# A change to a kernel

A Trainium2 kernel in raw Bass. Each change is traced through the code before it is run; then its result is given, and at the end why.

## The inputs

From the reference program:

~~~python
D_MODEL = 1024
BATCH = 1
SEQ = 256
DEPTH = 2
GRID_W = 64
HEAD_DIM = 128
ATTN_WIDTH = D_MODEL
N_HEADS = ATTN_WIDTH // HEAD_DIM
N_KV_HEADS = 2
GROUP = N_HEADS // N_KV_HEADS
KV_WIDTH = N_KV_HEADS * HEAD_DIM
Q_BLOCK = 128
ROPE_THETA = 10000.0
ROPE_HALF = HEAD_DIM // 2
POOL_WINDOWS = (2, 4, 8, 16)
N_POOL_GROUPS = 4
POOL_WIDTH = D_MODEL // 2
POOL_GROUP_DIM = POOL_WIDTH // N_POOL_GROUPS
IN_COLS = ATTN_WIDTH + 2 * KV_WIDTH + POOL_WIDTH + 2 * D_MODEL
N_PEER_HEADS = 8
PEER_QUERY_DIM = 512
SUBKEY_DIM = PEER_QUERY_DIM // 2
N_KEYS = 128
N_EXPERTS = N_KEYS * N_KEYS
PEER_TOPK = 16
TOKEN_BLOCK = 128
N_ADA = 6
EPS = 1e-6
CTX_LEN = 256
N_HEADS_2 = 16
HEAD_DIM_2 = D_MODEL // N_HEADS_2
D_FF = 2816
N_MIXERS = 2
NA_KH_MAX = 8
NA_KW = 16
NA_QC = 16
NA_KBW = 2 * NA_KW
CONV_W = 3
ROPE_BASE = 10000.0
N_MOD = 9
N_NA_LAYERS = (DEPTH + N_MIXERS - 1) // N_MIXERS
N_CONV_LAYERS = DEPTH // N_MIXERS
DN_ALPHA = (2.0 * DEPTH) ** 0.25
LN_EPS = 1e-6
def setup_inputs(seed=0):
    out = dict(first_inputs(seed))
    for name, value in second_inputs(seed + 1).items():
        if name != "x":
            out[name + "_2"] = value
    return out
def setup_inputs(seed=0):
    import zlib
    import numpy as np
    out = dict(_drawn_inputs(seed))
    spreads = {}
    factors = {'ada_b': 3.935,
     'norm_mix_w': 3.745,
     'q_norm_w': 8.0,
     'k_norm_w': 8.0,
     'pool_scale': 4.09,
     'norm_ffn_w': 2.795,
     'ctx_2': 200.0,
     'ada_b_2': 4.44,
     'na_rpb_2': 64.0,
     'c_ctx_2': 8.0}
    for name, (base, spread) in spreads.items():
        noise = np.random.default_rng([zlib.crc32(name.encode()), seed]).standard_normal(out[name].shape)
        drawn = base * np.exp(spread * noise) if base else spread * noise
        out[name] = jnp.asarray(drawn.astype(out[name].dtype))
    for name, factor in factors.items():
        out[name] = (out[name] * factor).astype(out[name].dtype)
    return out
~~~

## The kernel

This version passes the check below. Parts that the changes do not touch are left out, as marked.

~~~python
from collections import namedtuple
import numpy as np
import concourse.bass as bass
from concourse import mybir
from concourse.alu_op_type import AluOpType as ALU
F32 = mybir.dt.float32
F32R = mybir.dt.float32r
U32 = mybir.dt.uint32
ACT = mybir.ActivationFunctionType
AX = mybir.AxisListType
P = 128
D = 1024
KT = D // P
T = 256
TT = T // P
DEPTH = 2
GRID_W = 64
# ... lines 18 to 22 left out
PEER_HEADS, TOPK, KEYS = 8, 16, 128
LISTS = 2 * PEER_HEADS
QK_HEADS = HEADS + KV_HEADS
HEADS2, HEAD_DIM2 = 16, 64
FF_TILES = 22
ROWS = T // GRID_W
NA_KW = 16
# ... lines 30 to 121 left out
    at, out = 0, {}
# ... lines 123 to 129 left out
    at, out = 0, {}
# ... lines 131 to 142 left out
        self.at = {}
    def __call__(self, name, k=1):
        self.at[name] = self.at.get(name, 0) + k
        return self.at[name]
def build(nc, ctx, stream, columns, tables, x_in, ctx_in, rpb, h_spill, out):
    stages, ring, _ = plan()
    place = {(st.name, k): q for q, (st, k) in ring.items()}
    made = operands_made()
# ... lines 151 to 154 left out
    def sem(name):
        return ctx.enter_context(nc.semaphore(name))
    X = sb("X", [P, KT, T])
    XH = sb("XH", [P, KT, T], F32R)
    XL = sb("XL", [P, KT, T], F32R)
# ... lines 160 to 163 left out
    side = sb("side", [P, 3072])
# ... lines 165 to 169 left out
    HOT = BATCH * P
# ... lines 171 to 173 left out
    HS = side[:, 5 * HOT:5 * HOT + 2 * T].rearrange("p (n w) -> p n w", w=T)
    arena_at = -(-nc.sbuf_base // 32) * 32
    arena = sb("arena", [P, T * KEYS])
# ... lines 177 to 179 left out
    ident = sb("ident", [P, P])
    iota = sb("iota", [P, P])
    mean_d = sb("mean_d", [P, P])
    head_pick = sb("head_pick", [P, 2 * QK_HEADS - 1])
    eps = sb("eps", [P, 1])
    cs = sb("cs", [P, 3, KT])
    mod1 = sb("mod1", [P, DEPTH, 48])
    mod2 = sb("mod2", [P, DEPTH, 72, 2])
    mod2_flat = mod2[:, :, :, :].rearrange("p l n c -> p (l n c)")
    scale = sb("scale", [P, KT])
    coef = sb("coef", [P, 2, KT])
    view_coef = sb("view_coef", [P, 2, KT])
    routed = sb("routed", [P, 3, T])
    rows = sb("rows", [P, 2 * KT * P // 4])
    GROUPS, GROUP = 4, 32
# ... lines 195 to 201 stand in the diff
    def tiles(at, n, w=T):
        return arena[:, at:at + n * w].rearrange("p (n w) -> p n w", w=w)
    def spread(view, n):
        return view.unsqueeze(1).broadcast_to([P, n, view.shape[-1]])
    def column(name, k=0, n=1):
        at = col_at[name][0]
        return cols[:, at + k:at + k + n]
    gates = arena[:, :].rearrange("p (t j) -> p t j", j=KEYS)
    PROJ, SQ, QW, ROT, ROPED, RMS = 0, 8192, 10752, 13312, 15872, 18432
# ... lines 211 to 214 left out
    MODUL, ATTNO = 12288, 8192
# ... lines 216 to 221 left out
    QT, KTL, VT, KTC, VTC, TMP, VNAT = 16384, 18432, 20480, 22528, 24576, 26624, 28672
    ZSQ = VNAT
# ... lines 224 to 249 left out
    tables_loaded = sem("tables_loaded")
# ... lines 251 to 255 left out
    block_turned = sem("block_turned")
    block_placed = sem("block_placed")
    mod_ready = sem("mod_ready")
# ... lines 259 to 268 stand in the diff
    centred = sem("centred")
    act_fn = sem("act_fn")
    ah_ready = sem("ah_ready")
# ... lines 272 to 274 left out
    space_free = sem("space_free")
# ... lines 276 to 294 left out
    sum_copied = [sem(f"sum_copied{i}") for i in range(TT)]
# ... lines 296 to 303 left out
    onehots_ready = sem("onehots_ready")
    unweighted_ready = sem("unweighted_ready")
    weighted_ready = sem("weighted_ready")
# ... lines 307 to 312 stand in the diff
    gate_banks_free = sem("gate_banks_free")
    evacuated = sem("evacuated")
    view_step = sem("view_step")
    view_ready = sem("view_ready")
# ... lines 317 to 320 left out
    SLOTS = 4
    BATCHES = T // BATCH
    block = ctx.enter_context(nc.Block())
# ... lines 324 to 329 stand in the diff
    @block.sync
    def _(sp):
        seen = Seen()
# ... lines 333 to 341 left out
        sp.dma_start(ident[:, :], tables[:, tab_at["ident"][0]:tab_at["ident"][0] + P]).then_inc(prepared, 16)
        sp.dma_start(iota[:, :], tables[:, tab_at["iota"][0]:tab_at["iota"][0] + P]).then_inc(prepared, 16)
        sp.dma_start(X[:, :, :], x_in).then_inc(x_loaded, 16)
        def load_h(l, j):
            sp.dma_start(HV[:, j % 4, :], h_spill[j, :, :]).then_inc(h_loaded[j % 4], 16)
        def load_values(l):
            st = stages[f"expert_v.{l}"]
            sp.wait_ge(onehots_free, 2 + BATCHES * (l + 1))
            for j in range(8):
                if j >= 4:
                    sp.wait_ge(gate_done, KEYS * l + j - 3)
                sp.wait_ge(h_stored[j % 2], 16 * (KEYS // 2 * l + j // 2 + 1))
                load_h(l, j)
                load(st.q + j)
            for n in range(2):
                sp.wait_ge(h_stored[n], 16 * KEYS // 2 * (l + 1))
            with sp.Fori(0, KEYS // 4 - 2) as i:
                for b in range(4):
                    sp.wait_ge(gate_done, KEYS * l + 8 + b - 3 + 4 * i)
# ... lines 361 to 397 left out
        for k in range(0, KT, 2):
            sp.wait_ge(x_done, KT * DEPTH + k + 2)
            sp.dma_start(out[:, k:k + 2, :], X[:, k:k + 2, :]).then_inc(stored, 16)
        sp.wait_ge(stored, 16 * KT // 2)
    @block.gpsimd
    def _(pool):
        pool.memset(mean_d[:, :], 1.0 / D).then_inc(constants_set, 1)
        pool.memset(eps[:, :], EPS).then_inc(constants_set, 1)
# ... lines 406 to 411 left out
        for l in range(DEPTH):
            if l:
                pool.wait_ge(space_free, l)
            pool.dma_start(A(TAB1, 2 * T + P + POOL_GROUPS * T),
                           tables[:, at1:at1 + 2 * T + P + POOL_GROUPS * T]).then_inc(tables_loaded, 16)
            U = stages[f"expert_u.{l}"]
# ... lines 418 to 423 stand in the diff
        for qb in range(TT):
            for r2 in range(2):
                row = 2 * qb + r2
# ... lines 427 to 433 stand in the diff
            pool.wait_ge(view_coef_ready, n + 1)
            for k in range(KT):
                pool.wait_ge(view_step, KT * n + k + 1)
                pool.tensor_scalar(X[:, k, :], X[:, k, :], view_coef[:, 1, k:k + 1], None, ALU.add)\
                    .then_inc(view_ready, 1)
    @block.scalar
    def _(act):
        seen = Seen()
        steps = Steps()
        raws = {}
        def hi(st, k, i=0, per=0):
            s, q = st.s + k, place[st.name, k]
            for half in range(2):
# ... lines 447 to 450 left out
                act.activation(wh[:, n % 4, :], raw[:, q % 4, HALF * half:HALF * (half + 1)],
                               ACT.Copy).then_inc(hi_ready, 1)
# ... lines 453 to 460 left out
            def step(k, i, per):
                hi(st, k + 1, i, per)
                take(k, i, per)
# ... lines 464 to 482 left out
        def to_arena(at, func=ACT.Copy, scale=1.0):
# ... lines 484 to 487 left out
        def pairs(st, nin, func, hooks=None, then=None, opened=False):
# ... lines 489 to 492 left out
            def first(j, i, body):
# ... lines 494 to 525 left out
        def operand(ks, source, shift=None, pair=first_pair):
            for k in ks:
                act.wait_ge(m_ready, seen("m_ready"))
                if shift is None:
                    act.activation(pair[0][:, k, :], source[:, k, :], ACT.Copy).then_inc(xh_ready, 1)
                else:
                    act.activation(pair[0][:, k, :], source[:, k, :], ACT.Identity, bias=shift(k)).then_inc(xh_ready, 1)
        def squares(view, sq, semaphore, name):
            for k in range(KT):
                if name is not None:
                    act.wait_ge(semaphore, seen(name))
                act.activation(A(sq + k * T, T), view[:, k, :], ACT.Square).then_inc(squares_ready, 1)
        def root(bank, dst):
            act.wait_ge(stat_ready, seen("stat_ready"))
# ... lines 540 to 554 stand in the diff
                act.activation(token_sums[:, 0, HALF * half:HALF * (half + 1)], banks[half][:, :],
                               ACT.Copy).then_inc(sum_copied[0], 1)
        act.wait_ge(prepared, 48)
        act.wait_ge(constants_set, 5)
        for k, name in enumerate(("c", "c_2", "c_ctx")):
            last = act.activation(cs[:, k, :], column(name, 0, KT), ACT.Silu)
# ... lines 561 to 564 left out
        act.activation(vectors[:, :, 2], cs[:, 0, :], ACT.Copy).then_inc(silu_ready, 1)
        def copy_block(n, used):
            act.wait_ge(raw_used, used)
            act.activation(rows[:, (n % 2) * BLOCK:(n % 2 + 1) * BLOCK], banks[6 + n % 2][:, 0:BLOCK],
                           ACT.Copy).then_inc(block_copied, 1)
        def place_block(n, nv, dst):
# ... lines 571 to 573 left out
            act.activation(dst.rearrange("p (g f v) -> p g f v", f=2, v=nv), turned[:, :, :, row:row + nv],
                           ACT.Copy).then_inc(block_placed, 1)
# ... lines 576 to 579 left out
        rms = A(RMS, T)
        modul = tiles(MODUL, KT)
# ... lines 582 to 587 left out
        hi(stages["w_in.0"], 0)
        hi(stages["w_in.0"], 1)
        act.wait_ge(x_loaded, 16)
# ... lines 591 to 597 stand in the diff
            act.wait_ge(group_free, 2 + st.g + QK_HEADS)
            act.activation(tiles(SQ, QK_HEADS), tiles(PROJ, QK_HEADS), ACT.Square).then_inc(head_squares, 1)
            product(st, to_arena(PROJ), 12, 14)
            act.wait_ge(v_transposed, seen("v_transposed"))
            act.activation(A(VN, 512), banks[7][:, :], ACT.Copy).then_inc(v_ready, 1)
            act.wait_ge(head_sums, l + 1)
            act.activation(arena[0:QK_HEADS, RMS:RMS + T], banks[6][0:QK_HEADS, 0:T], ACT.Sqrt,
                           bias=eps[0:QK_HEADS, 0:1]).then_inc(head_rms, 1)
# ... lines 606 to 608 left out
            def exps(h):
# ... lines 610 to 612 left out
                for qb in range(TT):
                    if hh >= 2:
                        act.wait_ge(transposed, hh - 1)
                    act.activation(A(PR + (h % 2) * 512 + qb * T, T), banks[(0, 1, 4, 5)[h % 4]][:, qb * T:(qb + 1) * T],
                                   ACT.Exp, bias=small[:, o + 2 + qb:o + 3 + qb], scale=softmax_scale,
                                   accum_out=small[:, o + 4 + qb:o + 5 + qb]).then_inc(exp_done, 1)
            exps(0)
            exps(1)
            for h in range(HEADS):
# ... lines 622 to 625 left out
                act.activation(A(PT + (h % 2) * 512, 512), banks[2 + h % 2][:, :], ACT.Copy).then_inc(pt_copied, 1)
# ... lines 627 to 629 left out
                act.activation(XH[:, h, :], banks[6 + h % 2][:, 0:T], ACT.Copy).then_inc(xh_ready, 1)
# ... lines 631 to 639 left out
            operand(range(KT), modul)
            def square_tile(k, bank, released):
                act.wait_ge(group_free, released)
                act.activation(arena[:, bass.ds(SQ + k * T, T)].unsqueeze(1), X[:, bass.ds(k, 1), :],
# ... lines 644 to 650 stand in the diff
            for c in range(4):
                if c == 3:
                    hi(U, 0)
                for tt in range(TT):
                    if tt == 0:
# ... lines 656 to 658 left out
                    act.activation(A(SCORES + tt * LISTS * KEYS + c * 512, 512), banks[6 + tt][:, :],
                                   ACT.Copy).then_inc(route_evacuated, 1)
            def row_highs(j, i=0):
                act.wait_ge(gate_done, KEYS * l + j + 1 + 4 * i)
                if j >= 2:
                    act.wait_ge(halves_free, SLOTS + 2 * (V.s + j - 2 + 1) + 8 * i)
                act.activation(AH[:, j % 2, :], AP_[:, j % 2, :], ACT.Copy).then_inc(row_high, 1)
            first, first_block = l * BATCHES, 6 + BLOCKS_PER_LAYER * l
            used = stages[MIXED_ADA[l][0]].r
            for u in range(KEYS):
# ... lines 669 to 674 left out
                if 0 <= b < BATCHES:
                    act.wait_ge(unweighted_ready, first + b + 1)
                    act.wait_ge(onehots_free, first + b + 1)
# ... lines 678 to 683 left out
                if l or u >= 2:
                    act.wait_ge(h_stored[u % 2], 16 * (KEYS // 2 * l + u // 2))
                act.activation(HS[:, u % 2, :], banks[4 + (U.g + u) % 2][:, 0:T], ACT.Gelu).then_inc(group_free, 1)
                b = u - GATES_FROM - 2
                if 0 <= b < BATCHES:
                    act.wait_ge(onehots_free, 2 + first + b + 1)
                    act.activation(A(b * HOT, HOT), banks[b % 2][:, :], ACT.Copy).then_inc(gate_banks_free, 1)
# ... lines 691 to 694 left out
                if n is not None:
                    place_block(first_block + n, *block_home(first_block + n))
                if u in EXP_AT:
                    act.wait_ge(top_shifted, seen("top_shifted"))
                    w = A(CHOICES + 384 * EXP_AT.index(u) + 256, P)
# ... lines 700 to 712 stand in the diff
            hi(stages["ffn.0.0" if l else "w_in.1"], 1)
        ctx_tiles, modul, rms = tiles(CTX, KT), tiles(TMP, KT), A(RMS2, T)
        def shift_of(l, base, side):
            return lambda k: mod2[:, l, base + k:base + k + 1, side]
        shift = lambda k: coef[:, 1, k:k + 1]
        def stream_root(bank, updates):
            if updates:
                act.wait_ge(view_ready, 1 + KT * updates)
            root(bank, rms)
        def layer_norm(updates, func=ACT.Silu):
# ... lines 723 to 732 stand in the diff
            hooks[6 + n] = lambda n=n: operand((2 * n, 2 * n + 1), modul, shift_of(0, 0, 0), second_pair)
        pairs(stages["ffn.0.0"], 2, ACT.Silu, hooks, then=stages["ffn.0.0.x"], opened=True)
        def context_squares():
            seen("stat_ready")
            squares(ctx_tiles, ZSQ, centred, "centred")
# ... lines 738 to 755 left out
        def values(kts):
            for kt in kts:
                for c in range(2):
                    act.wait_ge(v_transposed, seen("v_transposed"))
                    act.activation(A(VNAT + kt * D + c * 512, 512), banks[6 + c][:, :], ACT.Copy).then_inc(v_ready, 1)
# ... lines 761 to 765 left out
        def exps2(h):
# ... lines 767 to 769 left out
            for qb in range(TT):
                if h >= 2:
                    act.wait_ge(transposed, DEPTH * HEADS + 2 * (h - 1))
                act.activation(A(PR2 + (h % 2) * 1024 + qb * 512, 512), banks[4 * (h % 2) + qb][:, :], ACT.Exp,
                               bias=small[:, o + 2 + qb:o + 3 + qb], scale=1.0,
# ... lines 775 to 819 left out
    def _(dve):
        seen = Seen()
        steps = Steps()
        tt_op = dve.tensor_tensor
        MUL, ADD, SUB = ALU.mult, ALU.add, ALU.subtract
        def step(ins):
            ins.then_inc(dve_step, steps.one())
        def settle():
            dve.wait_ge(dve_step, steps.n)
        def lo(st, k, i=0, per=0):
            s, q = st.s + k, place[st.name, k]
            for half in range(2):
                n = 2 * s + half
                dve.wait_ge(hi_ready, n + 1 + 2 * per * i)
                tt_op(wl[:, n % 4, :], raw[:, q % 4, HALF * half:HALF * (half + 1)], wh[:, n % 4, :].bitcast(F32),
                      SUB).then_inc(lo_ready, 1)
# ... lines 836 to 868 left out
        def pairs(st, nin, combine, hooks=None, then=None, opened=False):
# ... lines 870 to 873 left out
            def first(j, i, body):
# ... lines 875 to 917 left out
        def rest(ks, source, shift=None, pair=first_pair):
            for k in ks:
                dve.wait_ge(xh_ready, seen("xh_ready"))
                high = pair[0][:, k, :].bitcast(F32)
                if shift is None:
                    tt_op(pair[1][:, k, :], source[:, k, :], high, SUB).then_inc(xl_ready, 1)
                else:
                    dve.scalar_tensor_tensor(pair[1][:, k, :], source[:, k, :], shift(k), high, ADD,
                                             SUB).then_inc(xl_ready, 1)
        def scaled(ks, src, dst, factor, over=None):
            for k in ks:
# ... lines 929 to 932 left out
                ins.then_inc(m_ready, 1)
        def operand(src, dst, factor, shift, over=None, pair=first_pair):
            scaled((0, 1), src, dst, factor, over)
            for k in range(KT):
                rest((k,), dst, shift, pair)
                if k + 2 < KT:
                    scaled((k + 2,), src, dst, factor, over)
        def invert(rms):
# ... lines 941 to 951 stand in the diff
            if weight is not None:
                step(tt_op(dst, dst, weight, MUL))
                settle()
        def add_bias(l, which, placed):
            dve.wait_ge(block_placed, placed)
            if which == 1:
                step(tt_op(mod1[:, l, :], mod1[:, l, :], column(f"ada_b.{l}", 0, 48), ADD))
# ... lines 959 to 962 left out
        def stream_sum(factor, view, semaphore):
# ... lines 964 to 967 left out
            for k in range(KT):
                if k % 2 == 0:
                    dve.wait_ge(sum_turned, seen("sum_turned"))
                dve.scalar_tensor_tensor(view[:, k, :], turned_sum(k), factor(k), view[:, k, :], MUL,
                                         ADD).then_inc(semaphore, 1)
# ... lines 973 to 978 stand in the diff
            if l == 0:
                add_bias(0, 1, 6)
            shift1, scale1, gate1 = (lambda k, a=a: mod1[:, l, a + k:a + k + 1] for a in (0, 8, 16))
            shift2, _, _ = (lambda k, a=a: mod1[:, l, a + k:a + k + 1] for a in (24, 32, 40))
            modul = tiles(MODUL, KT)
            factor = lambda k: scale[:, k:k + 1]
            if l == 0:
# ... lines 986 to 993 stand in the diff
            dve.wait_ge(tables_loaded, 16 * (l + 1))
            dve.tensor_scalar(A(QW, 8 * T), A(PROJ, 8 * T), column(f"q_norm.{l}"), None, MUL).then_inc(weighted, 1)
            dve.tensor_scalar(A(QW + 8 * T, 2 * T), A(PROJ + 8 * T, 2 * T), column(f"k_norm.{l}"), None,
                              MUL).then_inc(weighted, 1)
# ... lines 998 to 1004 left out
            dve.reciprocal(inverse, inverse).then_inc(head_inverse, 1)
            product(st, None, 16, 17)
            for c in range(5):
                dve.wait_ge(swapped, seen("swapped"))
                tt_op(tiles(SQ + 512 * c, 2), banks[TURN_BANKS[c]][:, :].rearrange("p (n w) -> p n w", w=T),
                      spread(sin1, 2), MUL).then_inc(turned_used, 1)
# ... lines 1011 to 1024 left out
            for c in range(5):
                dve.wait_ge(inverse_spread, 5 * l + c + 1)
                tt_op(A(ROPED + 512 * c, 512), A(ROT + 512 * c, 512), banks[TURN_BANKS[c]][:, :],
                      MUL).then_inc(roped, 1)
# ... lines 1029 to 1063 left out
            for h in range(HEADS):
# ... lines 1065 to 1068 left out
                dve.wait_ge(xh_ready, seen("xh_ready"))
                tt_op(XL[:, h, :], banks[6 + h % 2][:, 0:T], XH[:, h, :].bitcast(F32), SUB).then_inc(xl_ready, 1)
# ... lines 1071 to 1073 left out
            for g in range(POOL_GROUPS):
                dve.tensor_scalar(modul[:, g, :], banks[g // 2][:, (g % 2) * T:(g % 2 + 1) * T],
                                  column(f"pool_scale.{l}", g), None, MUL).then_inc(m_ready, 1)
# ... lines 1077 to 1089 left out
            for b in range(4):
# ... lines 1091 to 1093 left out
                for k in (2 * b, 2 * b + 1):
                    tt_op(modul[:, k, :], tiles(ATTNO, KT)[:, k, :], A(PROJ + (24 + k) * T, T), ADD)\
                        .then_inc(m_ready, 1)
                if b:
                    rest((2 * b - 2, 2 * b - 1), modul)
            rest((KT - 2, KT - 1), modul)
            product(stages[f"w_out.{l}"], residual(lambda k: mod1[:, l, bass.ds(16 + k, 1)]),
# ... lines 1101 to 1108 stand in the diff
            fed = [1]
            def feed():
                lo(U, fed[0])
                fed[0] += 1
            for tt in range(TT):
                RI, RJ, RW = (CHOICES + 384 * tt + P * n for n in range(3))
                scores = tiles(SCORES + tt * LISTS * KEYS, LISTS, KEYS)
# ... lines 1116 to 1200 left out
            for tt in range(TT):
# ... lines 1202 to 1207 left out
                tt_op(w3, w3, small[:, 8:16].unsqueeze(2).broadcast_to([P, PEER_HEADS, TOPK]),
                      MUL).then_inc(choices_ready, 1)
                dve.wait_ge(choices_ready, TT * l + tt + 1)
# ... lines 1211 to 1223 left out
            first = l * BATCHES
            keys = spread(iota[:, :], BATCH)
            for b in range(BATCHES):
                feed()
                if b or l:
                    dve.wait_ge(weighted_ready, first + b)
                tt_op(batch(unweighted), keys, over_tokens(0, b), ALU.is_equal).then_inc(unweighted_ready, 1)
                dve.wait_ge(onehots_free, first + b + 1)
# ... lines 1232 to 1234 left out
            def gated(j, i=0, more=0):
                dve.wait_ge(h_loaded[j % 4], 16 * (KEYS // 4 * l + j // 4 + 1) + 16 * i)
                tt_op(AP_[:, j % 2, :].unsqueeze(2), HV[:, j % 4, :].unsqueeze(2),
                      gates[:, :, bass.ds(j + more, 1)], MUL).then_inc(gate_done, 1)
            def row_lows(j, i=0):
                dve.wait_ge(row_high, KEYS * l + j + 1 + 4 * i)
                if j >= 2:
                    dve.wait_ge(halves_free, SLOTS + 2 * (V.s + j - 2 + 1) + 8 * i)
                tt_op(AL[:, j % 2, :], AP_[:, j % 2, :], AH[:, j % 2, :].bitcast(F32), SUB).then_inc(row_ready, 1)
            if l == 0:
                add_bias(1, 1, 12)
                scale_plus_one(scale[:, :], mod1[:, 1, 8:16], column("norm_mix.1", 0, KT))
# ... lines 1247 to 1252 stand in the diff
            row_lows(0)
            gated(1)
# ... lines 1255 to 1290 stand in the diff
                dve.memset(view_coef[:, 1, :], 0.0).then_inc(view_coef_ready, 1)
            else:
                dve.tensor_scalar(view_coef[:, 1, :], column(bias, 0, KT), ALPHA, None, MUL)\
                    .then_inc(view_coef_ready, 1)
            settle()
        def residual_factor(l, base, side, res):
            step(dve.tensor_scalar(scale[:, :], modulation(l, base, 2, side), res, None, MUL))
            settle()
        def centre(view, tile_wise=True):
            dve.wait_ge(stat_ready, seen("stat_ready"))
            for k in range(KT):
                tt_op(view[:, k, :], view[:, k, :], banks[6][:, 0:T], SUB).then_inc(centred, 1)
            seen("stat_ready")
        def update_view(ks):
            for k in ks:
                dve.scalar_tensor_tensor(X[:, k, :], X[:, k, :], view_coef[:, 0, k:k + 1], rms, MUL, MUL)\
# ... lines 1307 to 1316 stand in the diff
        def pieces(at, src, over, shift, pair):
            out = {}
            for n in range(5):
                def piece(n=n):
                    if n:
                        rest((2 * n - 2, 2 * n - 1), modul, shift, pair)
# ... lines 1323 to 1336 left out
        dve.wait_ge(view_ready, 1)
# ... lines 1338 to 1352 left out
        dve.wait_ge(view_ready, 1 + KT)
# ... lines 1354 to 1373 left out
        def rope2(at, cos, sin, c, n):
# ... lines 1375 to 1378 left out
            tt_op(x, banks[c][:, :].rearrange("p (n w) -> p n w", w=T), spread(sin, 2), MUL).then_inc(turned_used, 1)
            dve.wait_ge(turned_used, 5 * DEPTH + n + 1)
            tt_op(x, x, tiles(TMP, 2), ADD).then_inc(roped, 1)
            dve.wait_ge(roped, 5 * DEPTH + n + 1)
# ... lines 1383 to 1390 left out
        def maxes2(h):
            o = (h % 2) * 8
            for qb in range(TT):
                bank = banks[4 * (h % 2) + qb]
                dve.wait_ge(scores_ready, DEPTH * HEADS + 2 * h + qb + 1)
                step(tt_op(bank[:, 0:T], bank[:, 0:T], A(BIAS + (qb * HEADS2 + h) * T, T), ADD))
            for qb in range(TT):
                dve.wait_ge(dve_step, steps.n - 1)
                step(dve.reduce_max(small[:, o + qb:o + qb + 1], banks[4 * (h % 2) + qb][:, :], AX.X))
            settle()
            dve.tensor_scalar(small[:, o + 2:o + 4], small[:, o:o + 2], -1.0, None, MUL).then_inc(negmax_ready, 1)
        def normalise2(h):
            o = (h % 2) * 8
            dve.wait_ge(exp_done, 2 * (DEPTH * HEADS + h + 1))
            step(dve.reciprocal(small[:, o + 6:o + 8], small[:, o + 4:o + 6]))
            settle()
            for qb in range(TT):
                p = A(PR2 + (h % 2) * 1024 + qb * 512, 512)
                dve.tensor_scalar(p, p, small[:, o + 6 + qb:o + 7 + qb], None, MUL).then_inc(probs_ready, 1)
        maxes2(0)
# ... lines 1411 to 1423 stand in the diff
        def coefficients(l, which, next_l, next_base):
            name = (f"ln_g.{l}.{which}", f"ln_b.{l}.{which}")
            operand_coefficients(next_l, next_base, 0, *name)
            stream_coefficients(*name)
# ... lines 1428 to 1436 stand in the diff
                if after is not None:
                    dve.wait_ge(view_ready, 1 + KT * updates)
# ... lines 1439 to 1442 left out
            dve.wait_ge(view_ready, 1 + KT * updates)
# ... lines 1444 to 1462 left out
        def convolve(k):
# ... lines 1464 to 1472 left out
            tt_op(modul[:, k, :], conv[:, k, :], b_gate[:, k, :], MUL).then_inc(m_ready, 1)
# ... lines 1474 to 1476 left out
        rest((0, 1, 2, 3, 4, 5), modul)
        convolve(KT - 1)
        rest((6, 7), modul)
        dve.wait_ge(view_ready, 1 + 5 * KT)
        residual_factor(1, 24, 0, 1.0)
        coefficients(1, 1, 1, 48)
        product(stages["conv_o"], residual(lambda k: scale[:, bass.ds(k, 1)]), then=stages["ffn.1.1"])
# ... lines 1484 to 1492 stand in the diff
        acts = [0]
        pe.sem_inc(halves_free, SLOTS)
        pe.sem_inc(onehots_free, 2)
        pe.sem_inc(group_free, 2)
        pe.sem_inc(gate_banks_free, 2)
        def three(out, n, a, b, moving_h, moving_l, start, stop, check=False):
            pe.matmul(out, wh[:, n % 4, a:b], moving_h, start=start, stop=False, skip_group_check=check)
            pe.matmul(out, wh[:, n % 4, a:b], moving_l, start=False, stop=False, skip_group_check=check)
            return pe.matmul(out, wl[:, n % 4, a:b], moving_h, start=False, stop=stop, skip_group_check=check)
        def tile(st, k, i, per, out, pair):
            awaited = st.name in made and k == 0 and per == 0
            for half in range(2):
                n = 2 * (st.s + k) + half
                pe.wait_ge(lo_ready, n + 1 + 2 * per * i)
                for kk in range(4):
                    kt = 4 * half + kk
                    if awaited:
                        pe.wait_ge(xl_ready, made[st.name] - KT + kt + 1)
# ... lines 1511 to 1548 left out
        def pairs(st, nin, hooks=None, pair=first_pair, before_acc=None):
# ... lines 1550 to 1553 left out
            def first(j, i, body):
# ... lines 1555 to 1585 left out
        def turn_sum():
            for half in range(2):
                n = seen("sum_copied")
                for tt in range(TT):
                    pe.wait_ge(sum_copied[tt], n)
                for o in range(4 * half, 4 * half + 4):
                    for tt in range(TT):
                        last = pe.transpose(turned_sum(o)[:, tt * P:(tt + 1) * P], token_sums[:, tt, o * P:(o + 1) * P],
                                            ident[:, :])
                    if o % 2:
                        last.then_inc(sum_turned, 1)
        def column_mean(view, bank, semaphore, name):
            for k in range(KT):
                pe.wait_ge(semaphore, seen(name))
                last = pe.matmul(bank[:, 0:T], mean_d[:, :], view[:, k, :], start=k == 0, stop=k == KT - 1)
# ... lines 1601 to 1623 stand in the diff
                pe.wait_ge(block_placed, n - 1)
            for f in range(2):
                last = pe.transpose(banks[2 + n % 2][:, f * P:(f + 1) * P],
                                    rows[:, (n % 2) * BLOCK + f * P:(n % 2) * BLOCK + (f + 1) * P], ident[:, :])
# ... lines 1628 to 1639 left out
            ada_unit(k // KT, k % KT, stages["ada1.0"].q + k)
            if k > KT and k % KT == 1:
                turn_block(k // KT - 1)
# ... lines 1643 to 1649 stand in the diff
            for g in range(KV_HEADS):
                for kt in range(TT):
                    last = pe.transpose(banks[7][:, (g * 2 + kt) * P:(g * 2 + kt + 1) * P],
                                        A(PROJ + (10 + g) * T + kt * P, P), ident[:, :])
# ... lines 1654 to 1699 left out
            for h in range(HEADS):
# ... lines 1701 to 1706 left out
                if h >= 2:
                    pe.wait_ge(xl_ready, made[f"attn_o.{l}"] - HEADS + h - 1)
# ... lines 1709 to 1723 left out
            pe.wait_ge(xl_ready, made[f"pool_o.{l}"])
            for k in range(POOL_GROUPS):
# ... lines 1726 to 1732 stand in the diff
            for c in range(4):
                q = st.q + c
                pe.wait_ge(raw_ready[q % 4], 16 * (q // 4 + 1))
                for tt in range(TT):
                    if c:
                        pe.wait_ge(route_evacuated, 8 * l + 2 * (c - 1) + tt + 1)
# ... lines 1739 to 1744 left out
                    last.then_inc(route_scores if tt == 0 else raw_used, 1)
            U, V = stages[f"expert_u.{l}"], stages[f"expert_v.{l}"]
            first, first_block = l * BATCHES, 6 + BLOCKS_PER_LAYER * l
            def spread_choices(b):
                pe.wait_ge(gate_banks_free, first + b + 1)
                pe.wait_ge(onehots_ready, first + b + 1)
                pe.wait_ge(weighted_ready, first + b + 1)
# ... lines 1752 to 1789 left out
        ctx_tiles, X_ = tiles(CTX, KT), X[:, :, :]
# ... lines 1791 to 1797 left out
            column_mean(ctx_tiles, banks[6], evacuated, "evacuated")
# ... lines 1799 to 1841 left out
        def scores2(h):
            hh = DEPTH * HEADS + h
            part = slice(64 * (h % 2), 64 * (h % 2) + 64)
            for qb in range(TT):
# ... lines 1846 to 1848 left out
                bank = banks[4 * (h % 2) + qb]
# ... lines 1850 to 1864 left out
        pe.wait_ge(roped, 5 * DEPTH + 8)
# ... lines 1866 to 1868 left out
        for h in range(HEADS2):
# ... lines 1870 to 1872 left out
            if h % 2 == 0 and h >= 4:
                pe.wait_ge(xl_ready, made["na_o"] - KT + (h - 4) // 2 + 1)
# ... lines 1875 to 1879 left out
                last = pe.matmul(banks[6 + (h // 2) % 2][part, 0:T], A(VNAT + kt * D + h * HEAD_DIM2, HEAD_DIM2),
                                 A(PT2 + (h % 2) * 1024 + kt * T, T), start=kt == 0, stop=kt == 3)
            last.then_inc(pv_done, 1)
# ... lines 1883 to 1891 stand in the diff
        finish_acc()
        turn_sum()
        stream_norm(evacuated, "evacuated")
        pairs(stages["ffn.1.0"], 2)
        finish_acc()
        turn_sum()
        stream_norm(evacuated, "evacuated")
        product(stages["conv_in"])
        product(stages["conv_o"])
        seen.at["group_free"] = 2 + stages["conv_o"].g
        stream_norm(group_free, "group_free")
# ... lines 1903 to 1909 stand in the diff
    def put(name, value):
        a, w = at[name]
        out[:, a:a + w] = value
    put("ident", np.eye(P, dtype=np.float32))
# ... lines 1914 to 1938 left out
    first = np.clip(qc - NA_KW // 2, 0, GRID_W - NA_KW)
# ... lines 1940 to 1947 left out
def fill_stream(i):
# ... lines 1949 to 1951 left out
        at = stages[name].source
        stream[at:at + len(units)] = units
    for l in range(DEPTH):
# ... lines 1955 to 1966 left out
        for k in range(2):
# ... lines 1968 to 1970 left out
            first = np.where(f == 0, 0, 3 * f - 1)
# ... lines 1972 to 1984 left out
    at, n = column_places()
# ... lines 1986 to 2033 left out
~~~

## The check

Each version is built for the chip and then run in the instruction-level simulator with its race detector on. The run must end, and the outputs must be finite and agree with the reference within bounds. A version can fail by a data race, a semaphore race, a deadlock, NaN or inf, wrong values, a read of memory that it has not written, or a refusal by the build. The simulator fills memory that was never written with NaN and refuses most reads of bytes that still belong to an earlier tile.

## Change 1, to the kernel above

~~~diff
--- before.py
+++ after.py
@@ -195,7 +195,7 @@
     vectors = sb("vectors", [P, KT, GROUP])
     BLOCK = KT * P // GROUPS
     small = sb("small", [P, 64])
-    TOKEN_RMS, TOKEN_INVERSE, UNREAD = 48, 50, 62
+    UNREAD = 62
     banks = [ctx.enter_context(nc.psum_tensor(f"bank{i}", [P, 512], F32)) for i in range(8)]
     def A(at, n):
         return arena[:, at:at + n]
@@ -259,10 +259,6 @@
     squares_ready = sem("squares_ready")
     stat_ready = sem("stat_ready")
     rms_ready = sem("rms_ready")
-    inverse_ready = sem("inverse_ready")
-    rms_spread = sem("rms_spread")
-    kept_spread = sem("kept_spread")
-    rms_copied = sem("rms_copied")
     m_ready = sem("m_ready")
     xh_ready = sem("xh_ready")
     xl_ready = sem("xl_ready")
@@ -307,6 +303,7 @@
     h_stored = [sem(f"h_stored{i}") for i in range(2)]
     h_loaded = [sem(f"h_loaded{i}") for i in range(4)]
     gate_done = sem("gate_done")
+    ctx_staged = [sem(f"ctx_staged{i}") for i in range(2)]
     row_high = sem("row_high")
     row_ready = sem("row_ready")
     onehots_free = sem("onehots_free")
@@ -324,6 +321,10 @@
     BLOCKS_PER_LAYER = MIXED_A // KT
     def after(u):
         return [4 * (u // 5) + u % 5] if u < MIXED_U and u % 5 < 4 else []
+    CTX_FROM = 103
+    def ctx_tile_at(j, late):
+        k, rest = divmod(j - late - CTX_FROM, 3)
+        return k if rest == 0 and 0 <= k < KT else None
     def block_after(u, late):
         n, rest = divmod(u - late - 8, 10)
         return n if rest == 0 and 0 <= n < BLOCKS_PER_LAYER else None
@@ -418,6 +419,12 @@
             for u in range(KEYS):
                 pool.wait_ge(group_free, 2 + U.g + u + 1)
                 pool.dma_start(h_spill[u, :, :], HS[:, u % 2, :]).then_inc(h_stored[u % 2], 16)
+        for n in range(2):
+            pool.wait_ge(h_stored[n], 16 * KEYS // 2 * DEPTH)
+        for k in range(KT):
+            if k >= 2:
+                pool.wait_ge(xl_ready, made["ffn.0.0"] - KT + k - 1)
+            pool.dma_start(HS[:, k % 2, :], ctx_in[:, k, :]).then_inc(ctx_staged[k % 2], 16)
         pool.wait_ge(space_free, DEPTH)
         pool.dma_start(tiles(CTX, KT), ctx_in).then_inc(tables_loaded, 16)
         pool.dma_start(A(TAB2, 4 * T + P + GRID_W), tables[:, at2:at2 + 4 * T + P + GRID_W]).then_inc(tables_loaded, 16)
@@ -427,7 +434,7 @@
                 dst = arena[64 * r2:64 * r2 + 64, BIAS + qb * HEADS2 * T:BIAS + (qb + 1) * HEADS2 * T]
                 pool.dma_start(dst.rearrange("p (h r) -> p h r", h=HEADS2),
                                rpb[:, :, (7 - row) * GRID_W:(7 - row + ROWS) * GRID_W]).then_inc(bias_loaded, 16)
-        pool.wait_ge(xl_ready, made["ffn.0.0"])
+        pool.wait_ge(tables_loaded, 64)
         pool.tensor_scalar(tiles(CTX, KT), tiles(CTX, KT), ALPHA, None, ALU.mult).then_inc(view_ready, 1)
         for n, name in enumerate(("ffn.0.0.x", "qkv", "ffn.0.1", "ffn.1.0", "conv_in", "ffn.1.1")):
             pool.wait_ge(xl_ready, made[name])
@@ -540,15 +547,11 @@
             act.activation(dst, bank, ACT.Sqrt, bias=eps[:, 0:1]).then_inc(rms_ready, 1)
         def take_table(func):
             act.activation(small[:, UNREAD:UNREAD + 1], eps[:, 0:1], func)
-        def token_root(bank, func):
-            act.wait_ge(stat_ready, seen("stat_ready"))
-            act.activation(small[:, TOKEN_RMS:TOKEN_RMS + TT], bank[:, 0:TT], ACT.Sqrt, bias=eps[:, 0:1])\
-               .then_inc(rms_ready, 1)
+        def token_root(bank, func, dst, updates=0):
+            if updates:
+                act.wait_ge(view_ready, 1 + KT * updates)
+            root(bank[:, 0:T], dst)
             take_table(func)
-        def keep_spread(bank, dst, updates):
-            act.wait_ge(view_ready, 1 + KT * updates)
-            act.wait_ge(kept_spread, seen("kept_spread"))
-            act.activation(dst, bank[:, 0:T], ACT.Copy).then_inc(rms_copied, 1)
         def copy_sum():
             act.wait_ge(acc_done, seen("acc_done"))
             for half in range(2):
@@ -591,7 +594,7 @@
         for l in range(DEPTH):
             take_table(ACT.Sqrt)
             squares(X, SQ, *((x_done, "x_done") if l else (None, None)))
-            token_root(banks[6], ACT.Sigmoid)
+            token_root(banks[6], ACT.Sigmoid, rms)
             operand(range(KT), modul, lambda k: mod1[:, l, k:k + 1])
             st = stages[f"w_in.{l}"]
             product(st, to_arena(PROJ), 0, 12, opened=True)
@@ -644,7 +647,7 @@
                                ACT.Square).then_inc(squares_ready, 1)
             take_table(ACT.Sqrt)
             product(stages[f"w_out.{l}"], square_tile, then=stages[f"query.{l}"], both=True)
-            token_root(banks[6], ACT.Gelu)
+            token_root(banks[6], ACT.Gelu, rms)
             operand(range(KT), modul, lambda k: mod1[:, l, 24 + k:25 + k])
             product(stages[f"query.{l}"], to_arena(QUERY), opened=True)
             U, V = stages[f"expert_u.{l}"], stages[f"expert_v.{l}"]
@@ -700,13 +703,18 @@
                     act.activation(w, w, ACT.Exp).then_inc(top_exp, 1)
             hi(V, 1)
             row_highs(1)
-            with act.Fori(0, KEYS // 4 - 1) as i:
+            unrolled = CTX_FROM - 1 if l else KEYS - 2
+            with act.Fori(0, unrolled // 4) as i:
                 for j in range(2, 6):
                     hi(V, j, i, 4)
                     row_highs(j, i)
-            for j in (KEYS - 2, KEYS - 1):
+            for j in range(2 + unrolled // 4 * 4, KEYS):
                 hi(V, j)
                 row_highs(j)
+                k = ctx_tile_at(j, 1) if l else None
+                if k is not None:
+                    act.wait_ge(m_ready, seen("m_ready"))
+                    act.activation(XH[:, k, :], HS[:, k % 2, :], ACT.Copy).then_inc(xh_ready, 1)
             hi(stages["ffn.0.0" if l else "w_in.1"], 0)
             if l == 0:
                 copy_sum()
@@ -723,10 +731,7 @@
             seen("stat_ready")
             take_table(ACT.Sqrt)
             squares(X, ZSQ, centred, "centred")
-            token_root(banks[7], func)
-            if updates < 6:
-                keep_spread(banks[0], rms, updates)
-        operand(range(KT), modul, shift_of(0, 0, 1))
+            token_root(banks[7], func, rms, updates)
         hooks = {-1: copy_sum, 0: lambda: squares(X, ZSQ, x_done, "x_done"),
                  4: lambda: stream_root(banks[6][:, 0:T], 0)}
         for n in range(4):
@@ -941,11 +946,6 @@
             dve.wait_ge(rms_ready, seen("rms_ready"))
             step(dve.reciprocal(rms, rms))
             settle()
-        def token_invert():
-            dve.wait_ge(rms_ready, seen("rms_ready"))
-            dve.reciprocal(small[:, TOKEN_INVERSE:TOKEN_INVERSE + TT], small[:, TOKEN_RMS:TOKEN_RMS + TT])\
-               .then_inc(inverse_ready, 1)
-            dve.wait_ge(rms_spread, seen("rms_spread"))
         def scale_plus_one(dst, src, weight=None):
             step(dve.tensor_scalar(dst, src, 1.0, None, ADD))
             settle()
@@ -973,6 +973,22 @@
         def rest_of_head(k):
             dve.wait_ge(xh_ready, seen("xh_ready"))
             tt_op(XL[:, k, :], banks[6 + k % 2][:, 0:T], XH[:, k, :].bitcast(F32), SUB).then_inc(xl_ready, 1)
+        def modulation(l, base, n, side):
+            return mod2[:, l, base + 8 * n:base + 8 * (n + 1), side]
+        def operand_coefficients(l, base, side, weight, bias=None):
+            step(dve.tensor_scalar(coef[:, 0, :], modulation(l, base, 1, side), 1.0, None, ADD))
+            settle()
+            if bias is not None:
+                step(tt_op(coef[:, 1, :], column(bias, 0, KT), coef[:, 0, :], MUL))
+                settle()
+                step(tt_op(coef[:, 1, :], coef[:, 1, :], modulation(l, base, 0, side), ADD))
+            else:
+                step(dve.tensor_copy(coef[:, 1, :], modulation(l, base, 0, side)))
+            if weight is not None:
+                step(tt_op(coef[:, 0, :], coef[:, 0, :], column(weight, 0, KT), MUL))
+            settle()
+        def context_factors():
+            operand_coefficients(0, 0, 1, None)
         dve.wait_ge(prepared, 48)
         X_ = X[:, :, :]
         for l in range(DEPTH):
@@ -986,8 +1002,8 @@
                 scale_plus_one(scale[:, :], mod1[:, l, 8:16], column(f"norm_mix.{l}", 0, KT))
                 lo(stages["w_in.0"], 0)
             lo(stages[f"w_in.{l}"], 1)
-            token_invert()
-            operand(X_, modul, factor, shift1, banks[6][:, T:2 * T])
+            invert(A(RMS, T))
+            operand(X_, modul, factor, shift1, A(RMS, T))
             st = stages[f"w_in.{l}"]
             product(st, None, 0, 12, opened=True)
             dve.wait_ge(group_free, 2 + st.g + QK_HEADS)
@@ -1101,8 +1117,8 @@
                     then=stages[f"query.{l}"])
             lo(stages[f"query.{l}"], 1)
             scale_plus_one(scale[:, :], mod1[:, l, 32:40], column(f"norm_ffn.{l}", 0, KT))
-            token_invert()
-            operand(X_, modul, factor, shift2, banks[6][:, T:2 * T])
+            invert(A(RMS, T))
+            operand(X_, modul, factor, shift2, A(RMS, T))
             product(stages[f"query.{l}"], None, opened=True)
             U, V = stages[f"expert_u.{l}"], stages[f"expert_v.{l}"]
             lo(U, 0)
@@ -1247,6 +1263,7 @@
             else:
                 for n in range(DEPTH):
                     add_bias(n, 2, 30)
+                context_factors()
             dve.wait_ge(gate_banks_free, 2 + BATCHES * (l + 1))
             gated(0)
             lo(V, 0)
@@ -1255,36 +1272,33 @@
             lo(V, 1)
             row_lows(1)
             gated(2)
-            with dve.Fori(0, KEYS // 4 - 1) as i:
+            unrolled = CTX_FROM - 1 if l else KEYS - 2
+            with dve.Fori(0, unrolled // 4) as i:
                 for j in range(2, 6):
                     lo(V, j, i, 4)
                     row_lows(j, i)
                     gated(j + 1, i, 4 * i)
-            lo(V, KEYS - 2)
-            row_lows(KEYS - 2)
-            gated(KEYS - 1)
-            lo(V, KEYS - 1)
-            row_lows(KEYS - 1)
+            for j in range(2 + unrolled // 4 * 4, KEYS):
+                lo(V, j)
+                row_lows(j)
+                if j + 1 < KEYS:
+                    gated(j + 1)
+                k = ctx_tile_at(j, 0) if l else None
+                if k is not None:
+                    dve.wait_ge(ctx_staged[k % 2], 16 * (k // 2 + 1))
+                    staged = HS[:, k % 2, :]
+                    dve.tensor_scalar(staged, staged, coef[:, 0, k:k + 1], coef[:, 1, k:k + 1], MUL, ADD)\
+                       .then_inc(m_ready, 1)
+                k = ctx_tile_at(j, 2) if l else None
+                if k is not None:
+                    dve.wait_ge(xh_ready, seen("xh_ready"))
+                    tt_op(XL[:, k, :], HS[:, k % 2, :], XH[:, k, :].bitcast(F32), SUB).then_inc(xl_ready, 1)
             lo(stages["ffn.0.0" if l else "w_in.1"], 0)
             dve.sem_inc(space_free, 1)
             if l == 0:
                 stream_sum(lambda k: mod1[:, 0, 40 + k:41 + k], X_, x_done)
         ctx_tiles, modul, rms = tiles(CTX, KT), tiles(TMP, KT), A(RMS2, T)
         factor, shift = (lambda k: coef[:, 0, k:k + 1]), (lambda k: coef[:, 1, k:k + 1])
-        def modulation(l, base, n, side):
-            return mod2[:, l, base + 8 * n:base + 8 * (n + 1), side]
-        def operand_coefficients(l, base, side, weight, bias=None):
-            step(dve.tensor_scalar(coef[:, 0, :], modulation(l, base, 1, side), 1.0, None, ADD))
-            settle()
-            if bias is not None:
-                step(tt_op(coef[:, 1, :], column(bias, 0, KT), coef[:, 0, :], MUL))
-                settle()
-                step(tt_op(coef[:, 1, :], coef[:, 1, :], modulation(l, base, 0, side), ADD))
-            else:
-                step(dve.tensor_copy(coef[:, 1, :], modulation(l, base, 0, side)))
-            if weight is not None:
-                step(tt_op(coef[:, 0, :], coef[:, 0, :], column(weight, 0, KT), MUL))
-            settle()
         def stream_coefficients(weight, bias=None):
             step(dve.tensor_scalar(view_coef[:, 0, :], column(weight, 0, KT), ALPHA, None, MUL))
             if bias is None:
@@ -1307,10 +1321,8 @@
                    .then_inc(view_step, 1)
         def ffn_combine(j, i, body, bank):
             return tt_op(AP_[:, j % 2, :], AG[:, j % 2, :], bank[:, T:2 * T], MUL)
-        operand_coefficients(0, 0, 1, None)
         lo(stages["ffn.0.0"], 1)
         dve.wait_ge(tables_loaded, 64)
-        operand(ctx_tiles, modul, factor, lambda k: mod2[:, 0, k:k + 1, 1])
         seen("stat_ready", 2 * DEPTH + 1)
         def last_experts():
             stream_sum(lambda k: mod1[:, DEPTH - 1, 40 + k:41 + k], X_, x_done)
@@ -1411,13 +1423,13 @@
         maxes2(1)
         normalise2(0)
         for h in range(HEADS2):
+            if h + 2 < HEADS2:
+                maxes2(h + 2)
             if h + 1 < HEADS2:
                 normalise2(h + 1)
             if h % 2 == 0 and h:
                 k = h // 2 - 1
                 rest_of_head(k)
-            if h + 2 < HEADS2:
-                maxes2(h + 2)
         rest_of_head(KT - 1)
         dve.wait_ge(view_ready, 1 + 2 * KT)
         residual_factor(0, 24, 0, 1.0)
@@ -1428,9 +1440,8 @@
         def layer_norm(then):
             centre(X_)
             lo(then, 1)
-            token_invert()
-            operand(X_, modul, factor, shift, banks[7][:, T:2 * T])
-            dve.wait_ge(rms_copied, seen("rms_copied"))
+            invert(rms)
+            operand(X_, modul, factor, shift, rms)
         def ffn(name, l, which, updates, then, after=None):
             def coefficients_after():
                 residual_factor(l, 0 if which == 0 else 48, 0, 0.5)
@@ -1484,9 +1495,9 @@
         layer_norm(stages["ffn.1.1"])
         ffn("ffn.1.1", 1, 2, 6, None)
         centre(X_)
-        token_invert()
+        invert(rms)
         for k in range(KT):
-            tt_op(X[:, k, :], X[:, k, :], banks[7][:, T:2 * T], MUL).then_inc(centred, 1)
+            tt_op(X[:, k, :], X[:, k, :], rms, MUL).then_inc(centred, 1)
     @block.tensor
     def _(pe):
         seen = Seen()
@@ -1601,23 +1612,6 @@
             last.then_inc(stat_ready, 1)
         def mean_square(sq, bank):
             column_mean(tiles(sq, KT), bank, squares_ready, "squares_ready")
-        def token_square(sq, bank, kept=None):
-            for k in range(KT):
-                pe.wait_ge(squares_ready, seen("squares_ready"))
-                for tt in range(TT):
-                    last = pe.matmul(bank[:, tt:tt + 1], A(sq + k * T + tt * P, P), mean_d[:, 0:1],
-                                     start=k == 0 and tt == 0, stop=k == KT - 1 and tt == 1, skip_group_check=True)
-            last.then_inc(stat_ready, 1)
-            pe.wait_ge(inverse_ready, seen("inverse_ready"))
-            spread_over(bank, T, rms_spread)
-            if kept is not None:
-                spread_over(kept, 0, kept_spread)
-        def spread_over(bank, first, done):
-            for tt in range(TT):
-                at = TOKEN_INVERSE + tt
-                last = pe.matmul(bank[:, first + tt * P:first + (tt + 1) * P],
-                                 small[:, at:at + 1].broadcast_to([P, P]), ident[:, :], start=True, stop=True)
-            last.then_inc(done, 1)
         def turn_block(n):
             pe.wait_ge(block_copied, n + 1)
             if n >= 2:
@@ -1643,7 +1637,7 @@
         turn_block(5)
         pe.wait_ge(block_placed, 6)
         for l in range(DEPTH):
-            token_square(SQ, banks[6])
+            mean_square(SQ, banks[6])
             st = stages[f"w_in.{l}"]
             product(st, 0, 14)
             pe.wait_ge(group_free, 2 + st.g + 12)
@@ -1726,7 +1720,7 @@
                 outer(st, k, 0, 0, pool_pair[0][:, k, :], pool_pair[1][:, k, :], k == 0, k == POOL_GROUPS - 1)
             finish_acc()
             product(stages[f"w_out.{l}"])
-            token_square(SQ, banks[6])
+            mean_square(SQ, banks[6])
             product(stages[f"query.{l}"])
             st = stages[f"sub_keys.{l}"]
             pe.wait_ge(group_free, 2 + stages[f"query.{l}"].g + 32)
@@ -1883,9 +1877,9 @@
             if h + 1 < HEADS2:
                 turn_probs2(h + 1)
         product(stages["na_o"])
-        def stream_norm(semaphore, name, kept=banks[0]):
+        def stream_norm(semaphore, name):
             column_mean(X_, banks[6], semaphore, name)
-            token_square(ZSQ, banks[7], kept)
+            mean_square(ZSQ, banks[7])
         seen.at["group_free"] = 2 + stages["na_o"].g
         stream_norm(group_free, "group_free")
         pairs(stages["ffn.0.1"], 2)
@@ -1903,7 +1897,7 @@
         pairs(stages["ffn.1.1"], 2)
         finish_acc()
         turn_sum()
-        stream_norm(evacuated, "evacuated", None)
+        stream_norm(evacuated, "evacuated")
 def shape_tables():
     at, n = table_places()
     out = np.zeros((P, n), np.float32)
~~~

### Trace

1. Hunks in order.
- TOKEN_RMS and TOKEN_INVERSE leave `small`. Four semaphores go; the list `ctx_staged` of two arrives.
- `CTX_FROM = 103` and `ctx_tile_at` are added.
- gpsimd stages eight context tiles into `HS`, and its CTX scaling now waits on `tables_loaded` 64.
- scalar: `token_root` calls `root` into an rms tile; `keep_spread` goes; layer 1's value loop unrolls its tail and writes `XH[:, k, :]`.
- vector: `token_invert` becomes `invert`; `modulation` and `operand_coefficients` move up; `context_factors` runs before the value loop; the tail writes HS and XL; `maxes2(h + 2)` moves ahead of `normalise2(h + 1)`; the `rms_copied` wait goes.
- tensor: `token_square` and `spread_over` become `mean_square`.

2. Loop bounds. For l = 0, `unrolled` = 126 and 126 // 4 = 31, the old KEYS // 4 - 1. The tail is `range(126, 128)`, as before. For l = 1, 102 // 4 = 25 trips cover j = 2..101 and the tail is 102..127. `hi`, `lo`, `row_highs` and `row_lows` use absolute counts, so i = 0 with j = 102 gives what the dynamic trip gave: trip 25, j = 2 waited for gate_done KEYS + 3 + 100 = KEYS + 103, and the unrolled one waits for KEYS + 102 + 1. `gated(j + 1)` covers 103..127 and stops. The lines that build `ring` are left out; `feed` already takes units one by one.

3. Schedule of context tiles. `divmod(j - late - 103, 3)` gives DVE scaling at j = 103, 106, ..., 124, ACT copying at 104, ..., 125 and the DVE subtraction at 105, ..., 126. All eight tiles fall under 128, so none is dropped.

4. Does HS get overwritten while still in use? gpsimd first waits `h_stored[n]` for 16 * 64 * 2 = 2048 on both slots. Every spill has read its slot, and every Gelu write preceded its spill. For k = 2 it waits xl_ready made - 8 + 1, the increment of tile 0's subtraction. For k = 7 it waits made - 8 + 6, tile 5's. Tile k - 2 in the same slot is therefore finished, on ACT as well, since the subtraction waited for `xh_ready`. No overlap is left on these slots.

5. Is `ctx_staged` ambiguous? Slot 0 carries k = 0, 2, 4, 6 with waits 16, 32, 48, 64. The next DMA on that semaphore is issued only after the prior tile's subtraction, hence after the wait for the prior full 16. The Trainium skill's DMA page warns about two DMAs in flight on one semaphore; there is never more than one here.

6. Handshake between DVE and ACT. DVE scales in place and increments `m_ready`; ACT waits and writes XH with `xh_ready`; DVE waits, then computes HS - XH. Eight increments of each replace the eight of the deleted `operand` calls on both sides, in the same program position relative to other users, so `Seen` counts and `made["ffn.0.0"]` stay consistent. The DVE read-after-write on HS passes through ACT's increment, so it is ordered.

7. Can this interlock? ACT at j = 104 needs gate_done of 104, issued by DVE at j = 103, and then tile 0's m_ready, also from j = 103. DVE at j = 105 needs row_high 105, which ACT issues after its j = 104 work, and xh_ready, already issued there. Last: DVE 124, ACT 125, DVE 126. gpsimd's staging precedes `space_free` 2, which DVE raises only after the loop, but staging needs only spills and xl_ready. The chain advances.

8. XH reuse: does the tensor engine still read it? The last reader of the query operand is expert_u. ACT's Gelu waits on expert_u's groups precede the value loop, and the value loop uses AH and AL. XL writes follow xh_ready. Closed.

9. Coefficients: who fills `coef`? `context_factors` writes 1 + scale into row 0 and copies shift into row 1, with `settle()` after each, following the block_placed 30 waits. The tail of `add_bias` is left out, yet `add_bias(1, 1, 12)` is followed directly by `scale_plus_one` reading its result. No printed line rewrites `coef` before j = 124. ctx * coef0 + coef1 equals the former modulated value plus shift.

10. CTX scaling. The old wait protected the operand reads of CTX; those reads now go to HS. 64 on `tables_loaded` is the sum of two layer loads and two later ones, so it certifies all four DMAs. `view_ready` still counts 1 first.

11. rms in the layer loop. `mean_square(SQ, banks[6])` fills columns 0..255 through `mean_d`, so every partition holds the mean. ACT writes A(18432, 256) and DVE inverts in place and settles. PROJ ends at 8192, SQ spans 8192..10752, MODUL 12288..14336, ROPED ends at 18432: no printed overlap. `head_rms` later writes this range after all m_ready reads, since the product needed xl_ready. On the second norm some attention offsets are left out, but attention is finished once w_out is squared. stat_ready and rms_ready still rise once each.

12. rms in the stream phase. After a `layer_norm`, DVE's `update_view` multiplies by `rms`, formerly a copy of the spread inverse and now the inverted tile itself. Overwriting is guarded by `act.wait_ge(view_ready, 1 + KT * updates)`; with updates = 6 this is 49, and gpsimd makes 1 + 48. `centre` still consumes two stat_ready counts, matched by `column_mean` plus `mean_square`. The tensor engine lost its wait on `inverse_ready`; does it overwrite bank 7 early? Its next product waits on xl_ready, which depends on ACT's read. Ordered.

13. Attention reorder. At h = 0, `maxes2(2)` waits for scores of head 2. Does that need `normalise2(1)`? `turn_probs2(h + 1)` is printed as the last item of the tensor loop. Initially `maxes2(1)` precedes `normalise2(0)`, so scores run two heads ahead; the scores call lies in left-out lines before it. `small` for parity h was released by `normalise2(h)`, which waited for exp_done of h, an iteration earlier. At h = 13, `maxes2(15)` precedes `normalise2(14)` likewise; h = 14 skips it. `rest_of_head` for the tensor wait at h is done at iteration h - 2. No cycle appears.

14. Forecast. Nothing followed to a failure. The riskiest new access is the staged DMA into HS, closed by the h_stored 2048 waits and the xl_ready wait per slot. What remains open is hidden aliasing of `side` and the unseen position of `scores2`. The version should pass.

Verdict before the run: it passes the check (chance of passing: 83 in 100).

### Result

The version passed the check. It also gave the right result on a Trainium2 chip.

## Why change 1 passed

A near version failed with a data race:

~~~text
RaceCondition: Single-core race (core 0)
READ(arena) without proper synchronization with prior op WRITE(arena) that updates tables_loaded to 48, but this READ only waited on tables_loaded >= 32. The prior op is SDMA packets on SWDGE queue 0 (qPoolDynamic) engines 0,1,2,3,4,5,6,7,8,9,10,11,12,13,14,15 (#266 on engine 0).
Prior Instruction I-2718 :  PL DMACopy wait:S[space_free]>=2 out=[dt.float32@arena_set:[[32768, 128], [1, 2048]]] in=[dt.float32@ctx_t_set:[[2048, 128], [1, 2048]]] queue=qPoolDynamic mode=Copy oob_is_err=True cce_op=AluOpType.bypass single_packet=False ant_dge_precooked=False  update:S[tables_loaded]+=16
[cut]
~~~

From that version to this one:

~~~diff
--- before.py
+++ after.py
@@ -435,5 +435,5 @@
                 pool.dma_start(dst.rearrange("p (h r) -> p h r", h=HEADS2),
                                rpb[:, :, (7 - row) * GRID_W:(7 - row + ROWS) * GRID_W]).then_inc(bias_loaded, 16)
-        pool.wait_ge(xl_ready, made["ffn.0.0"])
+        pool.wait_ge(tables_loaded, 64)
         pool.tensor_scalar(tiles(CTX, KT), tiles(CTX, KT), ALPHA, None, ALU.mult).then_inc(view_ready, 1)
         for n, name in enumerate(("ffn.0.0.x", "qkv", "ffn.0.1", "ffn.1.0", "conv_in", "ffn.1.1")):
~~~

The weakest place is gpsimd's in-place scaling of `tiles(CTX, KT)`, a read of bytes that a DMA on its own queue has just been told to write. `pool.wait_ge(tables_loaded, 64)` keeps it right: two layer loads, the `ctx_in` load and the `TAB2` load add 16 each, so 64 means that all four have landed.

The near version kept `pool.wait_ge(xl_ready, made["ffn.0.0"])`. That was enough in the passing kernel: vector raised those counts only after `dve.wait_ge(tables_loaded, 64)`, in an `operand` call that read CTX itself. The change makes the same counts from `HS` tiles inside the value loop, before `space_free` reaches 2 and so before the CTX load is issued. The wait then holds nothing back.

The message fits: the load "updates tables_loaded to 48", while the reader "only waited on tables_loaded >= 32". The 32 likely came through vector's `16 * (l + 1)` wait. The reading instruction is cut, so the Pool `tensor_scalar` is the likely one; the differing line points to it.

The deciding rule is in the DMA skill page: only the full semaphore count says that the data has landed. The page says that a shared queue does not order even a DMA's read after an earlier DMA's write; here the reader is a compute instruction, which needs that count as well. The chip run was also right.

The trace in hindsight. Step 10 decided it: "it certifies all four DMAs" recounts as 4 × 16 = 64. It gives only half of the old wait's role, though: besides guarding the operand reads it carried vector's wait for the load, which the HS staging removes. Step 14 ranked the staged DMA first, while the near run points to the CTX scaling. Steps 2, 8, 9, 11 and 13 rest partly on left-out lines (`ring`, the Gelu wait, the tail of `add_bias`, attention offsets, the `scores2` call). The result settles the doubts left open in step 14, aliasing of `side` and the position of `scores2`, for this run of the check.

To carry over. When a change makes a semaphore's increments come from a different buffer or an earlier point, recheck every other wait on that semaphore for a DMA completion it used to imply, and look for a direct wait on that DMA's full count.
